# A change to a kernel

A Trainium2 kernel in raw Bass. Each change is traced through the code before it is run; then its result is given, and at the end why.

## The inputs

From the reference program:

~~~python
D_MODEL = 1024
BATCH = 1
SEQ = 256
DEPTH = 1
CHUNK = 64
CONV_WIDTH = 1024
CONV_K = 3
SSM_WIDTH = 512
SSM_GROUP = 16
SSM_GROUPS = SSM_WIDTH // SSM_GROUP
SSM_STATE = 64
DT_MIN = 1e-3
DT_MAX = 1e-1
N_BRANCHES = 2
IN_COLS = 3 * CONV_WIDTH + SSM_WIDTH + N_BRANCHES * D_MODEL
N_EXPERT_GROUPS = 4
EXPERTS_PER_GROUP = 8
N_EXPERTS = N_EXPERT_GROUPS * EXPERTS_PER_GROUP
EXPERT_FF = 512
TOP_K_INNER = 2
EPS = 1e-6
kernel_name = "hybrid_conv_s5_hiermoe_block"
_drawn_inputs = setup_inputs
def setup_inputs(seed: int = 0) -> dict:
    key = jax.random.key(seed)
    ks = jax.random.split(key, 24)
    f32 = jnp.float32
    nrm = lambda k, shape, scale: jax.random.normal(k, shape, f32) * scale
    L_, D = DEPTH, D_MODEL
    G, N, H = SSM_GROUPS, SSM_STATE, SSM_GROUP
    return {
        "x": nrm(ks[0], (BATCH, SEQ, D), 1.0),
        "norm_mix": 1.0 + nrm(ks[1], (L_, D), 0.01),
        "w_in": nrm(ks[2], (L_, D, IN_COLS), D ** -0.5),
        "conv_w": nrm(ks[3], (L_, CONV_K, 1, CONV_WIDTH), CONV_K ** -0.5),
        "conv_b": nrm(ks[4], (L_, CONV_WIDTH), 0.01),
        "w_conv_out": nrm(ks[5], (L_, CONV_WIDTH, D), CONV_WIDTH ** -0.5),
        "ssm_a_re": -0.5 + nrm(ks[6], (L_, G, N), 0.01),
        "ssm_a_im": jnp.pi * jnp.arange(N, dtype=f32)[None, None, :] + nrm(ks[7], (L_, G, N), 0.01),
        "ssm_log_dt": jax.random.uniform(ks[8], (L_, G), f32, math.log(DT_MIN), math.log(DT_MAX)),
        "ssm_b_re": nrm(ks[9], (L_, G, N, H), (2 * H) ** -0.5),
        "ssm_b_im": nrm(ks[10], (L_, G, N, H), (2 * H) ** -0.5),
        "ssm_c_re": nrm(ks[11], (L_, G, H, N), (2 * N) ** -0.5),
        "ssm_c_im": nrm(ks[12], (L_, G, H, N), (2 * N) ** -0.5),
        "ssm_d": nrm(ks[13], (L_, SSM_WIDTH), 1.0),
        "w_glu_a": nrm(ks[14], (L_, SSM_WIDTH, D), SSM_WIDTH ** -0.5),
        "w_glu_b": nrm(ks[15], (L_, SSM_WIDTH, D), SSM_WIDTH ** -0.5),
        "gate_bias": nrm(ks[16], (L_, N_BRANCHES, D), 0.01),
        "w_o": nrm(ks[17], (L_, D, D), D ** -0.5),
        "norm_ffn": 1.0 + nrm(ks[18], (L_, D), 0.01),
        "w_route_group": nrm(ks[19], (L_, D, N_EXPERT_GROUPS), D ** -0.5),
        "b_route_group": nrm(ks[20], (L_, N_EXPERT_GROUPS), 0.01),
        "w_route_expert": nrm(ks[21], (L_, D, N_EXPERTS), D ** -0.5),
        "b_route_expert": nrm(ks[22], (L_, N_EXPERTS), 0.01),
        "w_gate": nrm(jax.random.fold_in(ks[23], 0), (L_, N_EXPERTS, D, EXPERT_FF), D ** -0.5),
        "w_up": nrm(jax.random.fold_in(ks[23], 1), (L_, N_EXPERTS, D, EXPERT_FF), D ** -0.5),
        "w_down": nrm(jax.random.fold_in(ks[23], 2), (L_, N_EXPERTS, EXPERT_FF, D), EXPERT_FF ** -0.5),
        "norm_final": 1.0 + nrm(jax.random.fold_in(ks[23], 3), (D,), 0.01),
    }
def setup_inputs(seed=0):
    import zlib
    import numpy as np
    out = dict(_drawn_inputs(seed))
    spreads = {}
    factors = {'conv_b': 3.541,
     'ssm_a_re': 64.0,
     'ssm_log_dt': 16.452,
     'ssm_b_re': 25.32,
     'ssm_b_im': 17.075,
     'ssm_c_im': 12.059,
     'gate_bias': 8.0,
     'norm_ffn': 2.712,
     'b_route_group': 3.612,
     'b_route_expert': 8.0,
     'norm_final': 34.49,
     'ssm_a_im': 4.196,
     'ssm_c_re': 8.0}
    for name, (base, spread) in spreads.items():
        noise = np.random.default_rng([zlib.crc32(name.encode()), seed]).standard_normal(out[name].shape)
        drawn = base * np.exp(spread * noise) if base else spread * noise
        out[name] = __import__('jax').numpy.asarray(drawn.astype(out[name].dtype))
    for name, factor in factors.items():
        out[name] = (out[name] * factor).astype(out[name].dtype)
    return out
~~~

## The kernel

This version passes the check below. Parts that the changes do not touch are left out, as marked.

~~~python
from contextlib import ExitStack
import concourse.bass as bass
from concourse import mybir
D = 1024
T = 256
P = 128
KD = D // P
TB = T // P
SSM = 512
YB = SSM // P
GROUPS, STATE, GH = 32, 64, 16
ST = GROUPS * STATE // P
NEG, EG, NE = 4, 8, 32
FF = 512
KF = FF // P
EPS = 1e-6
UNIT = 4096
RING = 8
MIX_UNITS = 17
SLOTS = 32
PACK = P // SLOTS
PACKS = NE // PACK
PACK_UNITS = 12
BODY_PACKS = 2
BODY_UNITS = BODY_PACKS * PACK_UNITS
BODIES = PACKS // BODY_PACKS
ROUNDS = T // SLOTS
UNSELECTED = 1.0e4
TWO_PI = 6.283185307179586
PI_HI, PI_MID = 6.28125, 0.0019350051879882812
PI_LO = TWO_PI - PI_HI - PI_MID
ROUNDER = 12582912.0
PI_CLAMP = 3.1415925
EULER = 2.718281828459045
MASKED = -1.0e30
R_GMIX, R_CONVW, R_CONVB, R_GATEB, R_SSMD, R_ARE, R_AIM, N_ROWS = 0, 8, 32, 40, 56, 60, 76, 92
EVEN_BANKS, ODD_BANKS = (0, 1, 4, 5), (2, 3, 6, 7)
N_MAIN = 48
S5_LAG = 2
def mixer_schedule():
    order, step = [], 0
    for g in range(N_MAIN):
        order.append(("main", g))
        if g >= 4 and g % 2 == 0 and step < ST + S5_LAG:
            order.append(("s5", step))
            step += 1
    while step < ST + S5_LAG:
        order.append(("s5", step))
        step += 1
    return order
def block_kernel(nc, x_in, norm_mix, w_in, conv_w, conv_b, w_conv_out, a_re, a_im, log_dt, b_re, b_im,
# ... lines 52 to 56 left out
    ALU = mybir.AluOpType
    ACT = mybir.ActivationFunctionType
    AX = mybir.AxisListType
    SCHEDULE = mixer_schedule()
    ctx = ExitStack()
    with ctx:
        def sb(name, shape, dt=f32):
            return ctx.enter_context(nc.sbuf_tensor(name, shape, dt))
        def sem(name):
            return ctx.enter_context(nc.semaphore(name))
# ... lines 67 to 70 left out
        ident = sb("ident", [P, P])
        ones = sb("ones", [P, P])
        s5c = sb("s5c", [P, 16, ST])
        dt_t = sb("dt_t", [P, ST])
        eul = sb("eul", [P, ST])
        par_i = sb("par_i", [P, 1], i32)
        par = sb("par", [P, 2])
        ptmp = sb("ptmp", [P, 2, ST, 8])
        stat = sb("stat", [P, 12])
        halfneg = sb("halfneg", [P, 2])
        wr = sb("wr", [P, KD, NEG + NE])
        br = sb("br", [P, NEG + NE])
        rs = sb("rs", [P, 16, TB])
        iota = sb("iota", [P, NE])
        slot_no = sb("slot_no", [P, SLOTS])
        member = sb("member", [P, TB, NE], bf16)
        upper16 = sb("upper16", [P, P], bf16)
        ones16 = sb("ones16", [P, P], bf16)
        cnt_f = sb("cnt_f", [P, 1])
        most = sb("most", [P, 1], i32)
        def region(name, n):
            flat = sb(name, [P, n])
            def view(at, *shape):
                size = 1
                for d in shape:
                    size *= d
                assert at + size <= n
                names = "abcd"[:len(shape)]
                form = f"p ({' '.join(names)}) -> p {' '.join(names)}"
                return flat[:, at:at + size].rearrange(form, **dict(zip(names, shape)))
            return view
        x_region = region("x_region", UNIT)
        hT = x_region(TB * D, KD, T)
        x_sb = x_region(0, TB, D)
# ... lines 105 to 130 left out
        g_fin = y_region(0, D)
        conv_region = region("conv_region", 8 * T + 8)
        xs = conv_region(0, 2, T)
        v_sb = conv_region(2 * T, 2, T + 2)
        ct = conv_region(4 * T + 4, 2, T)
        gate = conv_region(6 * T + 4, 2, T)
        rt = conv_region(0, TB, 12, NE)
        sel = conv_region(768, TB, PACK, SLOTS)
        wsel = conv_region(1024, TB, PACK, SLOTS)
        wselT = conv_region(1280, TB, P)
        weight = conv_region(1536, TB, NE)
        rank = conv_region(1600, TB, NE)
        s5_region = region("s5_region", UNIT)
        BT = s5_region(0, YB, 2, P)
        CT = s5_region(1024, 2, YB, P)
# ... lines 146 to 152 left out
        bank = [ctx.enter_context(nc.psum_tensor(f"bank{i}", [P, 512], f32)) for i in range(8)]
# ... lines 154 to 167 left out
        dve_step = sem("dve_step")
# ... lines 169 to 176 left out
        hT_act = sem("hT_act")
        hT_dve = sem("hT_dve")
# ... lines 179 to 212 left out
        wo_psum = sem("wo_psum")
        x2_ready = sem("x2_ready")
        xg_dve = sem("xg_dve")
        xg_pool = sem("xg_pool")
        h2_ready = sem("h2_ready")
        h2T_psum = sem("h2T_psum")
        logits_psum = sem("logits_psum")
        expin_ready = sem("expin_ready")
        exp_ready = sem("exp_ready")
        member_ready = sem("member_ready")
        rank_psum = sem("rank_psum")
        most_ready = sem("most_ready")
        sel_ready = sem("sel_ready")
        wsel_ready = sem("wsel_ready")
# ... lines 227 to 245 left out
        EXTRAS = 3
        order = [(MIX_UNITS + i) % RING for i in range(BODY_UNITS)]
        SLOT_OF = [RING, RING + 1] + order[:RING] + [RING + 2] + order[RING:BODY_UNITS - EXTRAS]
        slots = [(ring[:, i, :], loaded[i]) for i in range(RING)]
        slots += list(zip((extra0, extra1, extra2), extra_in))
        MIX_FILLS = [len(range(i, MIX_UNITS, RING)) for i in range(RING)] + [0] * EXTRAS
        def last_in_slot(v):
            earlier = [w for w in range(v) if SLOT_OF[w] == SLOT_OF[v]]
            later = [w for w in range(BODY_UNITS) if SLOT_OF[w] == SLOT_OF[v]]
            return earlier[-1] if earlier else later[-1] - BODY_UNITS
        def mix_slot(u):
            return ring[:, u % RING, :]
        def mix_loaded(eng, u):
            eng.wait_ge(loaded[u % RING], 16 * (u // RING + 1))
        def w8(u):
            return mix_slot(u).rearrange("p (k n) -> p k n", k=KD)
        def w4(u):
            return mix_slot(u).rearrange("p (k n) -> p k n", k=4)
        U_U, U_XBC, U_CO, U_GA, U_GB, U_GLUB, U_GLUA, U_WO = 0, 1, 7, 9, 11, 13, 14, 15
        def psum_half(i):
            return bank[i // 2][:, (i % 2) * T:(i % 2) * T + T]
        def scaled_half(b, h):
            half = slice(512 * h, 512 * h + 512)
            return (h2[:, b, :, 64 * h:64 * h + 64].rearrange("p k q -> p q k"),
                    x_sb[:, b, half].rearrange("p (q k) -> p q k", k=KD),
                    g_ffn[:, half].rearrange("p (q k) -> p q k", k=KD))
        block = ctx.enter_context(nc.Block())
        @block.sync
        def _(sp):
            def in_cols(c0):
                return w_in[0].rearrange("(k p) n -> p k n", p=P)[:, :, c0:c0 + 512]
# ... lines 277 to 284 left out
            for r, n, src in ((R_GMIX, KD, norm_mix[0]), (R_CONVW, 3 * KD, conv_w[0].rearrange("a b c -> (a b c)")),
                              (R_CONVB, KD, conv_b[0]), (R_GATEB, 2 * KD, gate_bias[0].rearrange("a c -> (a c)")),
                              (R_SSMD, YB, ssm_d[0]), (R_ARE, ST, a_re[0].rearrange("g n -> (g n)")),
                              (R_AIM, ST, a_im[0].rearrange("g n -> (g n)"))):
                sp.dma_start(rows[r:r + n, :], src.rearrange("(r c) -> r c", c=P)).then_inc(rows_in, 16)
            sp.dma_start(logdt_row[:], log_dt[0:1, :]).then_inc(rows_in, 16)
            for u, src in enumerate(sources):
                if u == 1:
                    for i, part in enumerate((b_re, b_im)):
                        sp.dma_start(bld[:, i], part[0].rearrange("(t g) n h -> (g n) t h", g=2)).then_inc(b_in, 16)
                    for i, part in enumerate((c_re, c_im)):
                        sp.dma_start(cld[:, i], part[0].rearrange("(b g) h n -> (g h) b n", g=8)).then_inc(c_in, 16)
                if u == 5:
                    sp.dma_start(wr[:, :, 0:NEG], w_rg[0].rearrange("(p k) n -> p k n", p=P)).then_inc(route_in, 16)
                    sp.dma_start(wr[:, :, NEG:], w_re[0].rearrange("(p k) n -> p k n", p=P)).then_inc(route_in, 16)
                    sp.dma_start(br[:, 0:NEG], b_rg.to_broadcast([P, NEG])).then_inc(route_in, 16)
                    sp.dma_start(br[:, NEG:], b_re_.to_broadcast([P, NE])).then_inc(route_in, 16)
                if u >= RING:
                    sp.wait_ge(units_used, u - RING + 1)
                sp.dma_start(mix_slot(u).rearrange("p (k n) -> p k n", k=src.shape[1]), src).then_inc(loaded[u % RING], 16)
            gate_v = w_gate[0].rearrange("e (p k) n -> p e (k n)", p=P)
            up_v = w_up[0].rearrange("e (p k) n -> p e (k n)", p=P)
            down_v = w_down[0].rearrange("e (p c) n -> p e (c n)", p=P)
            def load_round(bodies_before):
                with sp.Fori(0, BODIES) as it:
                    for v in range(BODY_UNITS):
                        pk, w = v // PACK_UNITS, v % PACK_UNITS
                        dst, landed = slots[SLOT_OF[v]]
                        first = it * (BODY_PACKS * PACK) + pk * PACK
                        last = last_in_slot(v)
                        if SLOT_OF[v] == RING + 2:
                            sp.wait_ge(logits_psum, 1)
                            sp.wait_ge(h2_ready, TB)
                        elif last < 0 and SLOT_OF[v] < RING:
                            sp.wait_ge(units_used, MIX_UNITS - RING + v - 1)
                        sp.wait_ge(expert_units, (bodies_before + it + 1) * BODY_UNITS + (last + 1))
                        if w < 8:
                            view = gate_v if w % 2 == 0 else up_v
                            src = view[:, bass.ds(first, PACK), (w // 2) * 1024:(w // 2 + 1) * 1024]
                        else:
                            src = down_v[:, bass.ds(first, PACK), (w - 8) * D:(w - 7) * D]
                        sp.dma_start(dst.rearrange("p (e n) -> p e n", e=PACK), src).then_inc(landed, 16)
            sp.wait_ge(s_ready, ST)
            sp.wait_ge(q_used, ST)
            load_round(0)
            sp.wait_ge(most_ready, 1)
            most_r = sp.value_load(most[0:1, 0:1], min_val=0, max_val=T)
            with sp.Fori(1, ROUNDS) as rnd:
                with sp.If(most_r > rnd * SLOTS):
                    load_round(rnd * BODIES)
            for b, done in ((1, out_dve), (0, out_act)):
                sp.wait_ge(done, 1)
                sp.dma_start(out[0, b * P:(b + 1) * P, :], x_sb[:, b, :]).then_inc(stored, 16)
            sp.wait_ge(stored, 16 * TB)
        @block.gpsimd
        def _(pool):
            steps = [0]
            def link(ins):
                steps[0] += 1
                ins.then_inc(pool_step, 1)
                pool.wait_ge(pool_step, steps[0])
            nc.gpsimd.memset(halfneg[:], -0.5)
            nc.gpsimd.memset(eul[:], EULER)
            nc.gpsimd.memset(ones[:], 1.0)
            nc.gpsimd.memset(ones16[:], 1.0)
            nc.gpsimd.memset(zb, 0.0)
            nc.gpsimd.memset(v_sb, 0.0)
            nc.gpsimd.memset(lowT[:, 1], 0.0)
            nc.gpsimd.memset(highT[:, 1], 0.0)
            nc.gpsimd.memset(lowT[:, 0], 1.0)
            nc.gpsimd.memset(highT[:, 0], 1.0)
            link(nc.gpsimd.memset(ident[:], 0.0))
            nc.gpsimd.affine_select(out=ident[:], in_=ident[:], compare_op=ALU.not_equal, fill=1.0, base=0,
# ... lines 358 to 362 left out
            nc.gpsimd.iota(slot_no[:], pattern=[[1, SLOTS]], base=0, channel_multiplier=0,
                           allow_small_or_imprecise_dtypes=True).then_inc(slots_moved, 1)
            nc.gpsimd.iota(par_i[:], pattern=[[0, 1]], base=0, channel_multiplier=1).then_inc(consts, 1)
            pool.wait_ge(meansq, 1)
            nc.gpsimd.tensor_tensor(stat[:, 4:6], stat[:, 2:4], halfneg[:], ALU.pow).then_inc(rstd, 1)
            pool.wait_ge(cols_ready, 2)
            nc.gpsimd.tensor_tensor(dt_t[:], eul[:], s5c[:, 0, :], ALU.pow).then_inc(dt_ready, 1)
            pool.wait_ge(expo_ready, 1)
            nc.gpsimd.tensor_tensor(s5c[:, 2, :], eul[:], s5c[:, 1, :], ALU.pow).then_inc(rho_ready, 1)
            pool.wait_ge(powers_ready, 1)
            def rotations(b):
                if b >= 2:
                    pool.wait_ge(rot_used, b - 1)
                lo = [lowT[:, i, 4 * b:4 * b + 4, :].unsqueeze(2).to_broadcast([P, 4, 16, 16]) for i in range(2)]
                hi = [highT[:, i, 4 * b:4 * b + 4, :].unsqueeze(3).to_broadcast([P, 4, 16, 16]) for i in range(2)]
                o = [rot[:, b % 2, i].rearrange("p t (h l) -> p t h l", l=16) for i in range(2)]
                tmp = rtmp.rearrange("p t (h l) -> p t h l", l=16)
                nc.gpsimd.tensor_tensor(o[0], lo[0], hi[0], ALU.mult)
                link(nc.gpsimd.tensor_tensor(tmp, lo[1], hi[1], ALU.mult))
                link(nc.gpsimd.tensor_tensor(o[0], o[0], tmp, ALU.subtract))
                nc.gpsimd.tensor_tensor(o[1], lo[0], hi[1], ALU.mult)
                link(nc.gpsimd.tensor_tensor(tmp, lo[1], hi[0], ALU.mult))
                nc.gpsimd.tensor_tensor(o[1], o[1], tmp, ALU.add).then_inc(rot_ready, 1)
                pool.wait_ge(rot_ready, b + 1)
            def state_sums(t):
                s, sp = s_sb[:, t % 4], sprod[:, t % 2]
                pool.wait_ge(q_ready, t + 1)
                nc.gpsimd.tensor_tensor(s[:, 0, :], s[:, 0, :], sp[:, 1, :], ALU.subtract)
                nc.gpsimd.tensor_tensor(s[:, 1, :], s[:, 1, :], sp[:, 0, :], ALU.add).then_inc(s_ready, 1)
            rotations(0)
            rotations(1)
            for t in range(ST):
                state_sums(t)
                if t % 4 == 3 and t // 4 + 2 < YB:
                    rotations(t // 4 + 2)
            pool.wait_ge(ffn_in, 16)
            for b in range(TB):
                pool.wait_ge(x2_ready, 2 * b + 1)
                nc.gpsimd.tensor_tensor(*scaled_half(b, 0), ALU.mult).then_inc(xg_pool, 1)
            for n in range(2):
                pool.wait_ge(meansq, 2 + n)
                nc.gpsimd.tensor_tensor(stat[:, 4:6], stat[:, 2:4], halfneg[:], ALU.pow).then_inc(rstd, 1)
        @block.scalar
        def _(act):
            steps = [0]
            def link(ins):
                steps[0] += 1
                ins.then_inc(act_step, 1)
                act.wait_ge(act_step, steps[0])
            for b in range(TB):
                act.dma_start(x_sb[:, b, :], x_in[0, b * P:(b + 1) * P, :]).then_inc(x_in_s[b], 16)
            for b in range(TB):
                act.wait_ge(x_in_s[b], 16)
                if b:
                    act.wait_ge(sumsq, b)
                nc.scalar.activation(hT[:, 0:4, :].rearrange("p k t -> p (k t)"), x_sb[:, b, :], ACT.Square, accum_out=stat[:, b:b + 1]).then_inc(sumsq, 1)
            act.wait_ge(cols_psum, 1)
            nc.scalar.activation(cols[:, 0:N_ROWS], bank[0][:, 0:N_ROWS], ACT.Copy).then_inc(cols_ready, 1)
# ... lines 421 to 425 left out
            for k in EVEN_BANKS:
                act.wait_ge(hT_psum, k - k % 2 + 2)
                nc.scalar.activation(hT[:, k, :], psum_half(8 + k), ACT.Copy,
                                     scale=cols[:, R_GMIX + k:R_GMIX + k + 1]).then_inc(hT_act, 1)
            act.wait_ge(angle_ready, 1)
            nc.scalar.activation(s5c[:, 5, :], s5c[:, 4, :], ACT.Sin)
# ... lines 432 to 463 left out
            def s5(t):
                if t >= 6 and (t - 6) % 4 == 0:
                    gelu((t - 6) // 4)
                if t == ST + S5_LAG - 1:
                    gelu(YB - 1)
            def gelu(b):
                act.wait_ge(ypre_ready, b + 1)
                nc.scalar.activation(yT[:, b, :], yT[:, b, :], ACT.Gelu_apprx_tanh).then_inc(y_ready, 1)
# ... lines 472 to 475 left out
            for b in range(TB):
                act.dma_start(x_sb[:, b, :], x_in[0, b * P:(b + 1) * P, :]).then_inc(x_in_s[b], 16)
            act.dma_start(g_ffn, norm_ffn.to_broadcast([P, D])).then_inc(ffn_in, 16)
            act.wait_ge(ga_used, KD)
            for n in range(KD):
# ... lines 481 to 484 left out
            act.wait_ge(glu_psum, 2 * KD)
            act.dma_start(g_fin, norm_final.unsqueeze(0).to_broadcast([P, D])).then_inc(fin_in, 16)
            for b in range(TB):
                act.wait_ge(x2_ready, 2 * (b + 1))
                act.wait_ge(sumsq, 2 + b)
                nc.scalar.activation(y_sb, x_sb[:, b, :], ACT.Square, accum_out=stat[:, b:b + 1]).then_inc(sumsq, 1)
            for k in EVEN_BANKS:
                act.wait_ge(h2T_psum, k - k % 2 + 2)
                nc.scalar.activation(hT[:, k, :], psum_half(8 + k), ACT.Copy).then_inc(hT_act, 1)
            act.wait_ge(h2T_psum, KD)
            act.wait_ge(rstd, 2)
            for b in range(TB):
                nc.scalar.activation(h2[:, b], h2[:, b], ACT.Copy, scale=stat[:, 4 + b:5 + b]).then_inc(h2_ready, 1)
            for n in range(2):
# ... lines 499 to 501 left out
                else:
                    ins = nc.scalar.activation(rs[:, 9, :], rs[:, 8, :], ACT.Exp)
                ins.then_inc(exp_ready, 1)
            def experts(rnd):
                with act.Fori(0, BODIES) as it:
                    for pk in range(BODY_PACKS):
                        done = rnd * PACKS + it * BODY_PACKS + (pk + 1)
                        act.wait_ge(gather_psum, done * 2 - 1)
                        nc.scalar.activation(xT[:, 0:4, :], bank[6][:].rearrange("p (k s) -> p k s", k=4),
                                             ACT.Copy).then_inc(xT_act, 1)
                        act.wait_ge(wselT_psum, done)
                        nc.scalar.activation(wselT, bank[5][:, 0:TB * P].rearrange("p (b t) -> p b t", b=TB),
                                             ACT.Copy).then_inc(wselT_ready, 1)
                        act.wait_ge(up_psum, done)
                        nc.scalar.activation(silu, bank[4][:], ACT.Silu).then_inc(silu_ready, 1)
                        act.wait_ge(actT_psum, done)
                        nc.scalar.activation(actT, bank[4][:].rearrange("p (c s) -> p c s", c=KF),
                                             ACT.Copy).then_inc(actT_ready, 1)
                        act.wait_ge(down_psum, done)
                        nc.scalar.activation(y_sb[:, 0:512], bank[6][:], ACT.Copy).then_inc(y_act, 1)
            experts(0)
            act.wait_ge(most_ready, 1)
            most_r = act.value_load(most[0:1, 0:1], min_val=0, max_val=T)
            with act.Fori(1, ROUNDS) as rnd:
                with act.If(most_r > rnd * SLOTS):
                    experts(rnd)
            act.wait_ge(moe_psum, 1)
            for b in range(TB):
                for h in range(2):
                    i = 2 * b + h
                    if b == 1:
                        act.wait_ge(fg_ready, h + 1)
# ... lines 534 to 536 left out
            act.wait_ge(fg_ready, 4)
            nc.scalar.activation(x_sb[:, 0, :], x_sb[:, 0, :], ACT.Copy, scale=stat[:, 4:5]).then_inc(out_act, 1)
        @block.vector
        def _(dve):
            steps = [0]
            def link(ins):
                steps[0] += 1
                ins.then_inc(dve_step, 1)
                dve.wait_ge(dve_step, steps[0])
            V = nc.vector
            def mean_square():
                V.tensor_scalar(stat[:, 2:4], stat[:, 0:2], 1.0 / D, EPS, ALU.mult, ALU.add).then_inc(meansq, 1)
# ... lines 549 to 551 left out
            for b in range(TB):
                V.tensor_scalar(xn[:, b, :], x_sb[:, b, :], stat[:, 4 + b:5 + b], None, ALU.mult).then_inc(xn_ready, 1)
            dve.wait_ge(cols_ready, 2)
            dve.wait_ge(dt_ready, 1)
            are, aim = cols[:, R_ARE:R_ARE + ST], cols[:, R_AIM:R_AIM + ST]
            def c(i):
                return s5c[:, i, :]
# ... lines 559 to 562 left out
            for part in (PI_HI, PI_MID, PI_LO):
                link(V.scalar_tensor_tensor(c(3), c(7), -part, c(3), ALU.mult, ALU.add))
            V.tensor_scalar(c(4), c(3), PI_CLAMP, -PI_CLAMP, ALU.min, ALU.max).then_inc(angle_ready, 1)
            for k in ODD_BANKS:
                dve.wait_ge(hT_psum, k - k % 2 + 2)
                V.tensor_scalar(hT[:, k, :], psum_half(8 + k), cols[:, R_GMIX + k:R_GMIX + k + 1], None, ALU.mult)\
                    .then_inc(hT_dve, 1)
            dve.wait_ge(consts, 2)
            link(V.tensor_scalar(par_i[:], par_i[:], 4, 1, ALU.logical_shift_right, ALU.bitwise_and))
# ... lines 572 to 609 left out
            def power(i, k, tbl):
                return tbl[:, i, :, k:k + 1]
# ... lines 612 to 646 left out
            def conv(j):
                s = j % 2
                w = [cols[:, R_CONVW + KD * i + j:R_CONVW + KD * i + j + 1] for i in range(3)]
                dve.wait_ge(xs_ready, j + 1)
                dve.wait_ge(xbc_psum, 3 * j + 3)
                link(V.tensor_tensor(v_sb[:, s, 2:T + 2], bank[2 * s + 1][:, T:2 * T], xs[:, s, :], ALU.mult))
                link(V.tensor_scalar(ct[:, 0, :], v_sb[:, s, 2:T + 2], w[2], cols[:, R_CONVB + j:R_CONVB + j + 1],
                                     ALU.mult, ALU.add))
                link(V.scalar_tensor_tensor(ct[:, 1, :], v_sb[:, s, 1:T + 1], w[1], ct[:, 0, :], ALU.mult, ALU.add))
                link(V.scalar_tensor_tensor(ct[:, 0, :], v_sb[:, s, 0:T], w[0], ct[:, 1, :], ALU.mult, ALU.add))
                V.tensor_tensor(z_sb[:, j, :], bank[2 * s + 1][:, 0:T], ct[:, 0, :], ALU.mult).then_inc(z_ready, 1)
                dve.wait_ge(z_ready, j + 1)
# ... lines 659 to 686 left out
            def y_pre(b):
                dve.wait_ge(q_used, 4 * b + 4)
                V.scalar_tensor_tensor(yT[:, b, :], uT[:, b, :], cols[:, R_SSMD + b:R_SSMD + b + 1],
                                       bank[6 + b % 2][:, 0:T], ALU.mult, ALU.add).then_inc(ypre_ready, 1)
            def main(g):
                if g < 24 and g % 3 == 2:
                    conv(g // 3)
                elif 32 <= g < 40:
                    n = g - 32
                    dve.wait_ge(ga_ready, n + 1)
                    V.tensor_tensor(mixed[:, n, :], mixed[:, n, :], gate[:, n % 2, :], ALU.mult).then_inc(ga_used, 1)
            def s5(t):
                if t < ST:
                    s5_step(t)
                if t >= 6 and (t - 6) % 4 == 0:
                    y_pre((t - 6) // 4)
                if t == ST + S5_LAG - 1:
                    y_pre(YB - 1)
# ... lines 705 to 716 left out
            for b in range(TB):
                dve.wait_ge(x_in_s[b], 32)
                for h in range(2):
                    xs_h = x_sb[:, b, 512 * h:512 * h + 512]
                    dve.wait_ge(wo_psum, 2 * b + h + 1)
                    V.tensor_tensor(xs_h, bank[4 + 2 * b + h][:], xs_h, ALU.add).then_inc(x2_ready, 1)
                dve.wait_ge(x2_ready, 2 * b + 2)
                V.tensor_tensor(*scaled_half(b, 1), ALU.mult).then_inc(xg_dve, 1)
            dve.wait_ge(sumsq, 4)
            mean_square()
            for k in ODD_BANKS:
                dve.wait_ge(h2T_psum, k - k % 2 + 2)
                V.tensor_copy(hT[:, k, :], psum_half(8 + k)).then_inc(hT_dve, 1)
            def per_token(ap, n):
                return ap.unsqueeze(2).to_broadcast([P, TB, n])
            def over_tokens(ap, n):
                return ap.unsqueeze(1).to_broadcast([P, TB, n])
            def rcol(i, n=NE):
                return rt[:, :, i, 0:n]
            def first_match(hot, values, best, n, tmp):
                link(V.tensor_tensor(tmp, values, per_token(best, n), ALU.is_equal))
                link(V.scalar_tensor_tensor(tmp, tmp, -64.0, over_tokens(iota[:, 0:n], n), ALU.mult, ALU.add))
                link(V.tensor_reduce(rs[:, 15, :], tmp, AX.X, ALU.min))
                link(V.tensor_tensor(hot, tmp, per_token(rs[:, 15, :], n), ALU.is_equal))
            dve.wait_ge(logits_psum, 1)
            dve.wait_ge(route_in, 64)
            logits = bank[4][:, 0:TB * (NEG + NE)].rearrange("p (b n) -> p b n", b=TB)
            dve.wait_ge(rstd, 2)
            for b in range(TB):
                r = stat[:, 4 + b:5 + b]
                V.scalar_tensor_tensor(rt[:, b, 2, 0:NEG], logits[:, b, 0:NEG], r, br[:, 0:NEG], ALU.mult, ALU.add)
                ins = V.scalar_tensor_tensor(rt[:, b, 3, :], logits[:, b, NEG:], r, br[:, NEG:], ALU.mult, ALU.add)
            link(ins)
            link(V.tensor_reduce(rs[:, 0, :], rcol(2, NEG), AX.X, ALU.max))
            V.tensor_tensor(rcol(0, NEG), rcol(2, NEG), per_token(rs[:, 0, :], NEG), ALU.subtract).then_inc(expin_ready, 1)
            first_match(rcol(4, NEG), rcol(2, NEG), rs[:, 0, :], NEG, rcol(5, NEG))
            link(V.tensor_scalar(rcol(5, NEG), rcol(4, NEG), -MASKED, MASKED, ALU.mult, ALU.add))
# ... lines 754 to 757 left out
            link(ins)
            link(V.tensor_reduce(rs[:, 1, :], rcol(6), AX.X, ALU.max))
            first_match(rcol(7), rcol(6), rs[:, 1, :], NE, rcol(9))
            link(V.scalar_tensor_tensor(rcol(6), rcol(7), 3.0 * MASKED, rcol(6), ALU.mult, ALU.add))
            link(V.tensor_reduce(rs[:, 2, :], rcol(6), AX.X, ALU.max))
            V.tensor_tensor(rs[:, 8, :], rs[:, 2, :], rs[:, 1, :], ALU.subtract).then_inc(expin_ready, 1)
            first_match(rcol(8), rcol(6), rs[:, 2, :], NE, rcol(9))
            V.tensor_tensor(member[:], rcol(7), rcol(8), ALU.add).then_inc(member_ready, 1)
            dve.wait_ge(exp_ready, 2)
            V.tensor_scalar(rs[:, 10, :], rs[:, 9, :], 1.0, None, ALU.add)
            link(V.tensor_reduce(rs[:, 11, :], rcol(1, NEG), AX.X, ALU.add))
            link(V.tensor_tensor(rs[:, 12, :], rs[:, 10, :], rs[:, 11, :], ALU.mult))
            link(V.reciprocal(rs[:, 13, :], rs[:, 12, :]))
            link(V.tensor_tensor(rs[:, 14, :], rs[:, 13, :], rs[:, 9, :], ALU.mult))
            V.tensor_tensor(rcol(9), rcol(7), per_token(rs[:, 13, :], NE), ALU.mult)
            link(V.tensor_tensor(rcol(10), rcol(8), per_token(rs[:, 14, :], NE), ALU.mult))
            V.tensor_tensor(weight, rcol(9), rcol(10), ALU.add)
            link(V.tensor_scalar(rcol(11), member[:], -UNSELECTED, UNSELECTED, ALU.mult, ALU.add))
            dve.wait_ge(rank_psum, 1)
            link(V.tensor_tensor(rank, rcol(11), bank[5][:, 0:2 * NE].rearrange("p (b n) -> p b n", b=TB), ALU.add))
            link(V.tensor_reduce(cnt_f[:], bank[5][:, 2 * NE:3 * NE], AX.X, ALU.max))
            V.tensor_copy(most[:], cnt_f[:]).then_inc(most_ready, 1)
            def experts(rnd):
                with dve.Fori(0, BODIES) as it:
                    for pk in range(BODY_PACKS):
                        done = rnd * PACKS + it * BODY_PACKS + (pk + 1)
                        first = it * (BODY_PACKS * PACK) + pk * PACK
                        shape = [P, TB, PACK, SLOTS]
                        dve.wait_ge(slots_moved, rnd + 1)
                        V.tensor_tensor(sel, slot_no[:].unsqueeze(1).unsqueeze(1).to_broadcast(shape),
                                        rank[:, :, bass.ds(first, PACK)].unsqueeze(3).to_broadcast(shape),
                                        ALU.is_equal).then_inc(sel_ready, 1)
                        dve.wait_ge(sel_ready, done)
                        V.tensor_tensor(wsel, sel,
                                        weight[:, :, bass.ds(first, PACK)].unsqueeze(3).to_broadcast(shape),
                                        ALU.mult).then_inc(wsel_ready, 1)
                        dve.wait_ge(gather_psum, done * 2)
                        V.tensor_copy(xT[:, 4:8, :], bank[7][:].rearrange("p (k s) -> p k s", k=4)).then_inc(xT_dve, 1)
                        dve.wait_ge(silu_ready, done)
                        dve.wait_ge(up_psum, done)
                        V.tensor_tensor(act_sb.rearrange("p c q -> p q c"),
                                        silu.rearrange("p (q c) -> p q c", c=KF),
                                        bank[5][:].rearrange("p (q c) -> p q c", c=KF), ALU.mult).then_inc(act_ready, 1)
                        dve.wait_ge(down_psum, done)
                        V.tensor_copy(y_sb[:, 512:D], bank[7][:]).then_inc(y_dve, 1)
                V.tensor_scalar(slot_no[:], slot_no[:], float(SLOTS), None, ALU.add).then_inc(slots_moved, 1)
            experts(0)
            dve.wait_ge(most_ready, 1)
            most_r = dve.value_load(most[0:1, 0:1], min_val=0, max_val=T)
            with dve.Fori(1, ROUNDS) as rnd:
                with dve.If(most_r > rnd * SLOTS):
                    experts(rnd)
            dve.wait_ge(moe_psum, 1)
            dve.wait_ge(fin_in, 16)
            for n, (b, h) in enumerate(((1, 0), (1, 1), (0, 0), (0, 1))):
                if b == 0:
                    dve.wait_ge(sumsq, 4 + h + 1)
                half = slice(512 * h, 512 * h + 512)
                V.tensor_tensor(x_sb[:, b, half], bank[2 * b + h][:], g_fin[:, half], ALU.mult).then_inc(fg_ready, 1)
            dve.wait_ge(sumsq, 8)
            link(V.tensor_tensor(stat[:, 0:2], stat[:, 6:10:2], stat[:, 7:11:2], ALU.add))
            mean_square()
            dve.wait_ge(rstd, 3)
            V.tensor_scalar(x_sb[:, 1, :], x_sb[:, 1, :], stat[:, 5:6], None, ALU.mult).then_inc(out_dve, 1)
        @block.tensor
        def _(pe):
            pe.sem_inc(expert_units, BODY_UNITS)
            MM = nc.tensor.matmul
            pe.wait_ge(consts, 1)
            pe.wait_ge(rows_in, 16 * 8)
            nc.tensor.transpose(bank[0][:, 0:N_ROWS], rows[:], ident[0:N_ROWS, 0:N_ROWS])
            MM(bank[0][:, 128:128 + GROUPS], ones[0:1, :], logdt_row[:], start=True, stop=True).then_inc(cols_psum, 1)
            for b in range(TB):
                pe.wait_ge(xn_ready, b + 1)
# ... lines 832 to 835 left out
            owed = [0]
            def project(dst, w, n, rhs, done, kn=KD, arrives=None):
                for k in range(kn):
                    if arrives is not None:
                        pe.wait_ge(arrives, k + 1)
                    ins = MM(dst, w[:, k, n * P:(n + 1) * P], rhs[:, k, :], start=k == 0, stop=k == kn - 1)
                    if k == 0 and owed[0]:
                        ins.then_inc(units_used, owed[0])
                        owed[0] = 0
                return ins.then_inc(done, 1)
            mix_loaded(pe, U_U)
            for i, k in enumerate(EVEN_BANKS + ODD_BANKS):
                pe.wait_ge(*((hT_act, i + 1) if i < 4 else (hT_dve, i - 3)))
                ins = MM(psum_half(4), w8(U_U)[:, k, 0:P], hT[:, k, :], start=i == 0, stop=i == KD - 1)
            ins.then_inc(u_psum, 1)
# ... lines 851 to 865 left out
            def main(g):
# ... lines 867 to 887 left out
                elif g < 40:
                    n = g - 32
                    pe.wait_ge(*((ya_ready, n + 5) if n < 4 else (ga_ready, n - 3)))
                    mix_loaded(pe, U_GA + n // 4)
                    project(bank[n % 4][:, 0:T], w8(U_GA + n // 4), n % 4, hT, ga_psum)
                else:
                    n = g - 40
                    pe.wait_ge(*((ga_ready, n + 5) if n < 4 else (gb_ready, n - 3)))
                    mix_loaded(pe, U_GB + n // 4)
                    project(bank[n % 4][:, 0:T], w8(U_GB + n // 4), n % 4, hT, gb_psum)
# ... lines 898 to 931 left out
            def project_out(k):
                pe.wait_ge(mixed_ready, k + 1)
                mix_loaded(pe, U_WO + k // 4)
                for b in range(TB):
                    for h in range(2):
                        ins = MM(bank[4 + 2 * b + h][:], mixed[:, k, b * P:(b + 1) * P],
                                 w4(U_WO + k // 4)[:, k % 4, 512 * h:512 * h + 512], start=k == 0, stop=k == KD - 1)
                        if k == KD - 1:
                            ins.then_inc(wo_psum, 1)
# ... lines 941 to 950 left out
                    pe.sem_inc(units_used, 3)
                if n >= 1:
                    project_out(n - 1)
            project_out(KD - 1)
            pe.wait_ge(wo_psum, 2 * TB)
            pe.sem_inc(units_used, 1)
            for b in range(TB):
                for h in range(2):
                    pe.wait_ge(x2_ready, 2 * b + h + 1)
                    MM(bank[2 * b + h][:], ident[:], x_sb[:, b, 512 * h:512 * h + 512], start=True, stop=True)
            for b in range(TB):
                pe.wait_ge(xg_pool, b + 1)
                pe.wait_ge(xg_dve, b + 1)
                for k in range(KD):
                    ins = nc.tensor.transpose(psum_half(8 + k)[:, b * P:(b + 1) * P], h2[:, b, k, :], ident[:])
                    if b == TB - 1:
                        ins.then_inc(h2T_psum, 1)
            pe.wait_ge(hT_act, KD)
            pe.wait_ge(hT_dve, KD)
            pe.wait_ge(route_in, 64)
            for b in range(TB):
                n = NEG + NE
                for k in range(KD):
                    ins = MM(bank[4][:, b * n:(b + 1) * n], hT[:, k, b * P:(b + 1) * P], wr[:, k, :],
                             start=k == 0, stop=k == KD - 1)
            ins.then_inc(logits_psum, 1)
            pe.wait_ge(member_ready, 1)
            MM(bank[5][:, 0:NE], upper16[:], member[:, 0, :], start=True, stop=True)
            MM(bank[5][:, NE:2 * NE], ones16[:], member[:, 0, :], start=True, stop=False)
            MM(bank[5][:, NE:2 * NE], upper16[:], member[:, 1, :], start=False, stop=True)
            MM(bank[5][:, 2 * NE:3 * NE], ones16[:], member[:, 0, :], start=True, stop=False)
            MM(bank[5][:, 2 * NE:3 * NE], ones16[:], member[:, 1, :], start=False, stop=True).then_inc(rank_psum, 1)
            def experts(rnd):
                with pe.Fori(0, BODIES) as it:
                    for pk in range(BODY_PACKS):
                        expert_pack(rnd, it, pk)
            def expert_pack(rnd, it, pk):
                done = rnd * PACKS + it * BODY_PACKS + (pk + 1)
                def unit(w):
                    v = pk * PACK_UNITS + w
                    slot = SLOT_OF[v]
                    dst, landed = slots[slot]
                    fills = (rnd * BODIES + it) * SLOT_OF.count(slot) + (MIX_FILLS[slot] + SLOT_OF[:v + 1].count(slot))
                    pe.wait_ge(landed, fills * 16)
                    return dst.rearrange("p (e n) -> p e n", e=PACK)
# ... lines 996 to 1048 left out
                for b in range(TB):
                    for h in range(2):
                        MM(bank[2 * b + h][:], wselT[:, b, :], y_sb[:, 512 * h:512 * h + 512],
                           start=False, stop=True, skip_group_check=True)
            experts(0)
            pe.wait_ge(most_ready, 1)
            most_r = pe.value_load(most[0:1, 0:1], min_val=0, max_val=T)
            with pe.Fori(1, ROUNDS) as rnd:
                with pe.If(most_r > rnd * SLOTS):
                    experts(rnd)
            MM(bank[4][:, 0:4], ident[:], ident[:, 0:4], start=True, stop=True).then_inc(moe_psum, 1)
_INS = ["x", "norm_mix", "w_in", "conv_w", "conv_b", "w_conv_out", "ssm_a_re", "ssm_a_im", "ssm_log_dt",
        "ssm_b_re", "ssm_b_im", "ssm_c_re", "ssm_c_im", "ssm_d", "w_glu_a", "w_glu_b", "gate_bias", "w_o",
        "norm_ffn", "w_route_group", "b_route_group", "w_route_expert", "b_route_expert", "w_gate", "w_up",
        "w_down", "norm_final"]
def kernel(**inputs):
    import numpy as np
    import concourse.bacc as bacc
    from concourse.bass_utils import run_bass_kernel_spmd
    nc = bacc.Bacc("TRN2", target_bir_lowering=False, num_devices=1, dynamic_dma_scratch_size=1024)
    arrays, args = {}, []
    for name in _INS:
        a = np.ascontiguousarray(inputs[name])
        arrays[f"in_{name}"] = a
        args.append(nc.dram_tensor(f"in_{name}", a.shape, mybir.dt.from_np(a.dtype), kind="ExternalInput").ap())
    args.append(nc.dram_tensor("out_dram", (1, T, D), mybir.dt.float32, kind="ExternalOutput").ap())
# ... lines 1075 to 1078 left out
~~~

## The check

Each version is built for the chip and then run in the instruction-level simulator with its race detector on. The run must end, and the outputs must be finite and agree with the reference within bounds. A version can fail by a data race, a semaphore race, a deadlock, NaN or inf, wrong values, a read of memory that it has not written, or a refusal by the build. The simulator fills memory that was never written with NaN and refuses most reads of bytes that still belong to an earlier tile.

## Change 1, to the kernel above

~~~diff
--- before.py
+++ after.py
@@ -36,6 +36,7 @@
 R_GMIX, R_CONVW, R_CONVB, R_GATEB, R_SSMD, R_ARE, R_AIM, N_ROWS = 0, 8, 32, 40, 56, 60, 76, 92
 EVEN_BANKS, ODD_BANKS = (0, 1, 4, 5), (2, 3, 6, 7)
 N_MAIN = 48
+N_LOGITS = NEG + NE
 S5_LAG = 2
 def mixer_schedule():
     order, step = [], 0
@@ -78,6 +79,7 @@
         ptmp = sb("ptmp", [P, 2, ST, 8])
         stat = sb("stat", [P, 12])
         halfneg = sb("halfneg", [P, 2])
+        minus_one = sb("minus_one", [P, TB])
         wr = sb("wr", [P, KD, NEG + NE])
         br = sb("br", [P, NEG + NE])
         rs = sb("rs", [P, 16, TB])
@@ -135,6 +137,7 @@
         ct = conv_region(4 * T + 4, 2, T)
         gate = conv_region(6 * T + 4, 2, T)
         rt = conv_region(0, TB, 12, NE)
+        lgT = conv_region(768, T)[0:N_LOGITS, :]
         sel = conv_region(768, TB, PACK, SLOTS)
         wsel = conv_region(1024, TB, PACK, SLOTS)
         wselT = conv_region(1280, TB, P)
@@ -216,7 +219,12 @@
         xg_pool = sem("xg_pool")
         h2_ready = sem("h2_ready")
         h2T_psum = sem("h2T_psum")
+        lgT_psum = sem("lgT_psum")
+        lgT_ready = sem("lgT_ready")
         logits_psum = sem("logits_psum")
+        residual_psum = sem("residual_psum")
+        group_sum = sem("group_sum")
+        weight_ready = sem("weight_ready")
         expin_ready = sem("expin_ready")
         exp_ready = sem("exp_ready")
         member_ready = sem("member_ready")
@@ -313,7 +321,7 @@
                         first = it * (BODY_PACKS * PACK) + pk * PACK
                         last = last_in_slot(v)
                         if SLOT_OF[v] == RING + 2:
-                            sp.wait_ge(logits_psum, 1)
+                            sp.wait_ge(residual_psum, 1)
                             sp.wait_ge(h2_ready, TB)
                         elif last < 0 and SLOT_OF[v] < RING:
                             sp.wait_ge(units_used, MIX_UNITS - RING + v - 1)
@@ -329,9 +337,10 @@
             load_round(0)
             sp.wait_ge(most_ready, 1)
             most_r = sp.value_load(most[0:1, 0:1], min_val=0, max_val=T)
-            with sp.Fori(1, ROUNDS) as rnd:
-                with sp.If(most_r > rnd * SLOTS):
-                    load_round(rnd * BODIES)
+            with sp.If(most_r > SLOTS):
+                with sp.Fori(1, ROUNDS) as rnd:
+                    with sp.If(most_r > rnd * SLOTS):
+                        load_round(rnd * BODIES)
             for b, done in ((1, out_dve), (0, out_act)):
                 sp.wait_ge(done, 1)
                 sp.dma_start(out[0, b * P:(b + 1) * P, :], x_sb[:, b, :]).then_inc(stored, 16)
@@ -344,6 +353,7 @@
                 ins.then_inc(pool_step, 1)
                 pool.wait_ge(pool_step, steps[0])
             nc.gpsimd.memset(halfneg[:], -0.5)
+            nc.gpsimd.memset(minus_one[:], -1.0)
             nc.gpsimd.memset(eul[:], EULER)
             nc.gpsimd.memset(ones[:], 1.0)
             nc.gpsimd.memset(ones16[:], 1.0)
@@ -395,11 +405,24 @@
                 state_sums(t)
                 if t % 4 == 3 and t // 4 + 2 < YB:
                     rotations(t // 4 + 2)
+            def route_weights():
+                pool.wait_ge(exp_ready, 2)
+                link(nc.gpsimd.tensor_scalar(rs[:, 10, :], rs[:, 9, :], 1.0, None, ALU.add))
+                pool.wait_ge(group_sum, 1)
+                link(nc.gpsimd.tensor_tensor(rs[:, 12, :], rs[:, 10, :], rs[:, 11, :], ALU.mult))
+                link(nc.gpsimd.tensor_tensor(rs[:, 13, :], rs[:, 12, :], minus_one[:], ALU.pow))
+                link(nc.gpsimd.tensor_tensor(rs[:, 14, :], rs[:, 13, :], rs[:, 9, :], ALU.mult))
+                pool.wait_ge(member_ready, 1)
+                nc.gpsimd.tensor_tensor(rt[:, :, 9, :], rt[:, :, 7, :], rs[:, 13, :].unsqueeze(2).to_broadcast([P, TB, NE]), ALU.mult)
+                link(nc.gpsimd.tensor_tensor(rt[:, :, 10, :], rt[:, :, 8, :], rs[:, 14, :].unsqueeze(2).to_broadcast([P, TB, NE]), ALU.mult))
+                nc.gpsimd.tensor_tensor(weight, rt[:, :, 9, :], rt[:, :, 10, :], ALU.add).then_inc(weight_ready, 1)
             pool.wait_ge(ffn_in, 16)
             for b in range(TB):
                 pool.wait_ge(x2_ready, 2 * b + 1)
                 nc.gpsimd.tensor_tensor(*scaled_half(b, 0), ALU.mult).then_inc(xg_pool, 1)
             for n in range(2):
+                if n == 1:
+                    route_weights()
                 pool.wait_ge(meansq, 2 + n)
                 nc.gpsimd.tensor_tensor(stat[:, 4:6], stat[:, 2:4], halfneg[:], ALU.pow).then_inc(rstd, 1)
         @block.scalar
@@ -522,9 +545,10 @@
             experts(0)
             act.wait_ge(most_ready, 1)
             most_r = act.value_load(most[0:1, 0:1], min_val=0, max_val=T)
-            with act.Fori(1, ROUNDS) as rnd:
-                with act.If(most_r > rnd * SLOTS):
-                    experts(rnd)
+            with act.If(most_r > SLOTS):
+                with act.Fori(1, ROUNDS) as rnd:
+                    with act.If(most_r > rnd * SLOTS):
+                        experts(rnd)
             act.wait_ge(moe_psum, 1)
             for b in range(TB):
                 for h in range(2):
@@ -738,9 +762,11 @@
                 link(V.scalar_tensor_tensor(tmp, tmp, -64.0, over_tokens(iota[:, 0:n], n), ALU.mult, ALU.add))
                 link(V.tensor_reduce(rs[:, 15, :], tmp, AX.X, ALU.min))
                 link(V.tensor_tensor(hot, tmp, per_token(rs[:, 15, :], n), ALU.is_equal))
+            dve.wait_ge(lgT_psum, 1)
+            V.tensor_copy(lgT, bank[4][0:N_LOGITS, 0:T]).then_inc(lgT_ready, 1)
             dve.wait_ge(logits_psum, 1)
             dve.wait_ge(route_in, 64)
-            logits = bank[4][:, 0:TB * (NEG + NE)].rearrange("p (b n) -> p b n", b=TB)
+            logits = bank[4][:, T:T + TB * N_LOGITS].rearrange("p (b n) -> p b n", b=TB)
             dve.wait_ge(rstd, 2)
             for b in range(TB):
                 r = stat[:, 4 + b:5 + b]
@@ -763,18 +789,12 @@
             V.tensor_tensor(rs[:, 8, :], rs[:, 2, :], rs[:, 1, :], ALU.subtract).then_inc(expin_ready, 1)
             first_match(rcol(8), rcol(6), rs[:, 2, :], NE, rcol(9))
             V.tensor_tensor(member[:], rcol(7), rcol(8), ALU.add).then_inc(member_ready, 1)
-            dve.wait_ge(exp_ready, 2)
-            V.tensor_scalar(rs[:, 10, :], rs[:, 9, :], 1.0, None, ALU.add)
-            link(V.tensor_reduce(rs[:, 11, :], rcol(1, NEG), AX.X, ALU.add))
-            link(V.tensor_tensor(rs[:, 12, :], rs[:, 10, :], rs[:, 11, :], ALU.mult))
-            link(V.reciprocal(rs[:, 13, :], rs[:, 12, :]))
-            link(V.tensor_tensor(rs[:, 14, :], rs[:, 13, :], rs[:, 9, :], ALU.mult))
-            V.tensor_tensor(rcol(9), rcol(7), per_token(rs[:, 13, :], NE), ALU.mult)
-            link(V.tensor_tensor(rcol(10), rcol(8), per_token(rs[:, 14, :], NE), ALU.mult))
-            V.tensor_tensor(weight, rcol(9), rcol(10), ALU.add)
+            dve.wait_ge(exp_ready, 1)
+            V.tensor_reduce(rs[:, 11, :], rcol(1, NEG), AX.X, ALU.add).then_inc(group_sum, 1)
+            dve.wait_ge(member_ready, 1)
             link(V.tensor_scalar(rcol(11), member[:], -UNSELECTED, UNSELECTED, ALU.mult, ALU.add))
             dve.wait_ge(rank_psum, 1)
-            link(V.tensor_tensor(rank, rcol(11), bank[5][:, 0:2 * NE].rearrange("p (b n) -> p b n", b=TB), ALU.add))
+            V.tensor_tensor(rank, rcol(11), bank[5][:, 0:2 * NE].rearrange("p (b n) -> p b n", b=TB), ALU.add)
             link(V.tensor_reduce(cnt_f[:], bank[5][:, 2 * NE:3 * NE], AX.X, ALU.max))
             V.tensor_copy(most[:], cnt_f[:]).then_inc(most_ready, 1)
             def experts(rnd):
@@ -788,6 +808,7 @@
                                         rank[:, :, bass.ds(first, PACK)].unsqueeze(3).to_broadcast(shape),
                                         ALU.is_equal).then_inc(sel_ready, 1)
                         dve.wait_ge(sel_ready, done)
+                        dve.wait_ge(weight_ready, 1)
                         V.tensor_tensor(wsel, sel,
                                         weight[:, :, bass.ds(first, PACK)].unsqueeze(3).to_broadcast(shape),
                                         ALU.mult).then_inc(wsel_ready, 1)
@@ -804,9 +825,10 @@
             experts(0)
             dve.wait_ge(most_ready, 1)
             most_r = dve.value_load(most[0:1, 0:1], min_val=0, max_val=T)
-            with dve.Fori(1, ROUNDS) as rnd:
-                with dve.If(most_r > rnd * SLOTS):
-                    experts(rnd)
+            with dve.If(most_r > SLOTS):
+                with dve.Fori(1, ROUNDS) as rnd:
+                    with dve.If(most_r > rnd * SLOTS):
+                        experts(rnd)
             dve.wait_ge(moe_psum, 1)
             dve.wait_ge(fin_in, 16)
             for n, (b, h) in enumerate(((1, 0), (1, 1), (0, 0), (0, 1))):
@@ -954,32 +976,44 @@
             project_out(KD - 1)
             pe.wait_ge(wo_psum, 2 * TB)
             pe.sem_inc(units_used, 1)
-            for b in range(TB):
-                for h in range(2):
-                    pe.wait_ge(x2_ready, 2 * b + h + 1)
-                    MM(bank[2 * b + h][:], ident[:], x_sb[:, b, 512 * h:512 * h + 512], start=True, stop=True)
+            def keep_clock(n):
+                for _ in range(n):
+                    MM(bank[7][:, 0:P], ident[:], ident[:], start=True, stop=True)
             for b in range(TB):
                 pe.wait_ge(xg_pool, b + 1)
                 pe.wait_ge(xg_dve, b + 1)
                 for k in range(KD):
+                    if b == 0 and k % 2 == 0:
+                        pe.wait_ge(x2_ready, k // 2 + 1)
                     ins = nc.tensor.transpose(psum_half(8 + k)[:, b * P:(b + 1) * P], h2[:, b, k, :], ident[:])
                     if b == TB - 1:
                         ins.then_inc(h2T_psum, 1)
-            pe.wait_ge(hT_act, KD)
-            pe.wait_ge(hT_dve, KD)
             pe.wait_ge(route_in, 64)
-            for b in range(TB):
-                n = NEG + NE
-                for k in range(KD):
-                    ins = MM(bank[4][:, b * n:(b + 1) * n], hT[:, k, b * P:(b + 1) * P], wr[:, k, :],
-                             start=k == 0, stop=k == KD - 1)
-            ins.then_inc(logits_psum, 1)
+            for k in range(KD):
+                if k in EVEN_BANKS:
+                    pe.wait_ge(hT_act, 4 + max(2, EVEN_BANKS.index(k) + 1))
+                else:
+                    pe.wait_ge(hT_dve, 4 + ODD_BANKS.index(k) + 1)
+                ins = MM(bank[4][0:N_LOGITS, 0:T], wr[:, k, :], hT[:, k, :], start=k == 0, stop=k == KD - 1)
+            ins.then_inc(lgT_psum, 1)
+            for b in range(TB):
+                for h in range(2):
+                    ins = MM(bank[2 * b + h][:], ident[:], x_sb[:, b, 512 * h:512 * h + 512], start=True, stop=True)
+                    if (b, h) == (0, 0):
+                        pe.wait_ge(lgT_ready, 1)
+                        for c in range(TB):
+                            ins = nc.tensor.transpose(bank[4][:, T + c * N_LOGITS:T + (c + 1) * N_LOGITS],
+                                                      lgT[:, c * P:(c + 1) * P], ident[0:N_LOGITS, 0:N_LOGITS])
+                        ins.then_inc(logits_psum, 1)
+            ins.then_inc(residual_psum, 1)
+            keep_clock(14)
             pe.wait_ge(member_ready, 1)
             MM(bank[5][:, 0:NE], upper16[:], member[:, 0, :], start=True, stop=True)
             MM(bank[5][:, NE:2 * NE], ones16[:], member[:, 0, :], start=True, stop=False)
             MM(bank[5][:, NE:2 * NE], upper16[:], member[:, 1, :], start=False, stop=True)
             MM(bank[5][:, 2 * NE:3 * NE], ones16[:], member[:, 0, :], start=True, stop=False)
             MM(bank[5][:, 2 * NE:3 * NE], ones16[:], member[:, 1, :], start=False, stop=True).then_inc(rank_psum, 1)
+            keep_clock(7)
             def experts(rnd):
                 with pe.Fori(0, BODIES) as it:
                     for pk in range(BODY_PACKS):
@@ -1053,9 +1087,10 @@
             experts(0)
             pe.wait_ge(most_ready, 1)
             most_r = pe.value_load(most[0:1, 0:1], min_val=0, max_val=T)
-            with pe.Fori(1, ROUNDS) as rnd:
-                with pe.If(most_r > rnd * SLOTS):
-                    experts(rnd)
+            with pe.If(most_r > SLOTS):
+                with pe.Fori(1, ROUNDS) as rnd:
+                    with pe.If(most_r > rnd * SLOTS):
+                        experts(rnd)
             MM(bank[4][:, 0:4], ident[:], ident[:, 0:4], start=True, stop=True).then_inc(moe_psum, 1)
 _INS = ["x", "norm_mix", "w_in", "conv_w", "conv_b", "w_conv_out", "ssm_a_re", "ssm_a_im", "ssm_log_dt",
         "ssm_b_re", "ssm_b_im", "ssm_c_re", "ssm_c_im", "ssm_d", "w_glu_a", "w_glu_b", "gate_bias", "w_o",
~~~

### Trace

1. The hunks, in order.
   - The constant `N_LOGITS` = 36.
   - `minus_one` [P, 2] in SBUF.
   - The view `lgT`, conv_region 768..1024, partitions 0..35.
   - Five semaphores: `lgT_psum`, `lgT_ready`, `residual_psum`, `group_sum`, `weight_ready`.
   - SP waits on `residual_psum` instead of `logits_psum` for slot RING + 2.
   - SP, ACT, DVE and PE wrap the later rounds in `If(most_r > SLOTS)`.
   - Pool gains a memset and `route_weights()`, which touches rs rows 9 to 14, rt rows 7 to 10 and `weight`.
   - DVE copies `lgT` out of bank 4, reads logits at columns 256..327, drops the weight arithmetic and one `link`, and waits on `weight_ready` in `experts`.
   - PE moves the residual matmuls, computes transposed logits, transposes them back, and adds `keep_clock` on bank 7.

2. Transposes of h2 now come before the residual matmuls. They write `psum_half(8 + k)`, bank 4 + k//2. Those banks held the `project_out` results that DVE reads in the `x2_ready` adds: bank 4, 5, 6, 7 for counts 1, 2, 3, 4. Does a b = 0 transpose overwrite unread data? The waits at k = 0, 2, 4, 6 ask for 1, 2, 3, 4. k = 4 (bank 6) waits for 3, and k = 6 (bank 7) for 4. Each bank is guarded by its own reader.

3. The residual matmuls lost `pe.wait_ge(x2_ready, 2 * b + h + 1)`. They read x_sb and write banks 0..3. The k = 6 wait has already required x2_ready 4 on the same queue, so both halves of both token blocks are written. They formerly started after count 1, so banks 0..3 are only touched later than before. No later printed compute instruction before the final section writes x_sb, and SP's load into slot RING + 2 waits for `residual_psum`.

4. Transposed logits: `MM(bank[4][0:N_LOGITS, 0:T], wr[:, k, :], hT[:, k, :], ...)`. Shapes: lhsT [128, 36], rhs [128, 256], output [36, 256], 1 KiB in one bank. Bank 4 also holds transposes k = 0 and 1, in both halves; can the first matmul collide with ACT reading the second half? For k = 0 the wait is hT_act >= 4 + max(2, 1) = 6. The first phase gave 4, so 6 means both k = 0 and k = 1 have been copied out.
   - k = 2 and 3 wait hT_dve 5 and 6, k = 6 and 7 wait 7 and 8, k = 4 and 5 wait hT_act 7 and 8. These match the order in which each engine writes hT.
   - While PE writes bank 4, ACT may read bank 6 and DVE banks 5 and 7. No bank is shared.

5. Round trip. DVE waits `lgT_psum`, copies bank 4 rows 0..35 to `lgT` and increments `lgT_ready`. PE issues the (0,0) residual into bank 0, waits `lgT_ready` 1, then transposes into bank 4 columns 256..291 and 292..327 with `ident[0:36, 0:36]`. Input [36, 128], output [128, 36]. DVE reads after `logits_psum`. PE then writes banks 1, 2, 3 and 7, never bank 4, so the DVE read does not meet a PE write. The Trainium skill's PSUM page says a `first_mm` clears bits, not data, over the bank, and nothing accumulates in bank 4 here. Token order: column c*128 + p goes to block c, partition p, as `logits[:, b]` expects. Values equal the old products.

6. Are the bytes of `lgT` free? v_sb spans 512..1028, read and written by DVE in `conv`, where each of these instructions is linked, so DVE has long waited for them. rt ends at 2 * 12 * 32 = 768. sel starts at 768 and overlaps: DVE writes sel only after waiting `logits_psum`, which the last PE read of lgT increments. That overlap is ordered.

7. `keep_clock` writes bank[7][:, 0:128]. DVE's last read of bank 7 before it is the copy of k = 6, 7, and PE waited hT_dve 8 for the k = 7 matmul. The next user is the expert code on PE itself (expert_pack is partly left out). DVE first reads bank 7 after `gather_psum`. Both batches, 14 and 7, precede that. During the second batch DVE reads bank 5 only.

8. Bits of banks 0..3. The accumulating matmuls with `start=False` rely on the residual matmuls having set them. `start=True` still runs once per bank, before `experts(0)`, and no added instruction uses banks 0..3. Nothing changes there.

9. SP's `residual_psum` is incremented by the last residual, after the lgT matmuls and transposes on the same queue. Matmuls complete in program order per the Trainium skill's TensorE page, so it covers the hT, wr and x_sb reads that `logits_psum` covered. Can SP deadlock? The only wait placed among the residuals is the one on DVE's `lgT_ready`; ahead of it stand PE's earlier waits on the same queue (such as `xg_pool`, `route_in`, `hT_act` and `hT_dve`), and DVE waits, among others, on PE and on sumsq 4 from ACT. None of these needs an expert unit.

10. Pool's `route_weights`. It runs after rstd 2 (n = 0) and before meansq 3 (n = 1). DVE raises meansq 3 after the experts, and the experts need `weight_ready`, which precedes that wait on Pool. No cycle.
    - rs[9]: exp_ready 2. rs[11]: `group_sum` from DVE after exp_ready 1, enough for rt row 1, because ACT produces it first.
    - rs[10], 12, 13, 14 are each linked. `minus_one` is set near Pool's start, ahead of many linked waits.
    - rt row 9 was DVE's `tmp` in `first_match(rcol(8), ...)`. Pool waits `member_ready`, incremented by a later DVE instruction after linked reads. Rows 7 and 8 are linked too.
    - The row 9 multiply has no link but the row 10 one has. Each core works through its queue in order on its own partitions, so completion of the second implies the first.

11. Pool operands are all SBUF, never PSUM. `pow` by -1 replaces reciprocal of (1 + e) times a sum of exponentials, at least 1, so it is finite. The weight bytes 1536..1600 overlap the tails of ct and gate, whose DVE reads precede `member_ready`.

12. DVE's `rank` loses its `link`. Its next readers are `sel` in `experts`. The following `cnt_f` reduce is linked and `most` follows. Does the wait cover rank? DVE is strict FIFO, and the linked reduce increments `dve_step` on completion after rank, so the wait orders rank before sel. The earlier form of `weight`, followed by a linked op, had this shape too, but the closing fact here is the wait itself.

13. The dropped exp_ready 2 wait on DVE: rs[8], read by ACT, and rs[9] are not rewritten by DVE. rt row 0, read by the first Exp, is not rewritten either. `rcol(11)` reads member after `member_ready` 1. `weight_ready` is raised once and waited at 1 in every body, never cleared, so each trip passes.

14. Nested `If` and `Fori`. With most_r <= 32, all of rounds 1..7 are skipped, exactly as each inner If would do. With 33 or more the old loop runs. All four engines test the same `most` cell after `most_ready`. Semaphore targets depend on `rnd`, unchanged. Whether the builder objects to a loop inside an If is not shown, though a loop inside an If already existed, since `experts(rnd)` holds a Fori.

15. Weighing: no fault found. The riskiest new access is the lgT matmul overwriting bank 4, closed by `4 + max(2, ...)`. Next is sel over lgT, closed by `logits_psum`. The forecast is a pass; the remaining doubt lies in unprinted aliases and the added control flow.

Verdict before the run: it passes the check (chance of passing: 86 in 100).

### Result

The version passed the check.

## Why change 1 passed

A near version failed with a data race:

~~~text
RaceCondition: Single-core race (core 0)
READ(member) without proper synchronization with prior op WRITE(member) which is DVE instruction #362, but this READ is only synchronized with DVE instructions through #361.
Prior Instruction I-1574 : DVE TensorTensor wait:S[dve_step]>=163 out=[dt.bfloat16@member_set:[[64, 128], [1, 64]]] in=[dt.float32@conv_region_set+224:[[2056, 128], [384, 2], [1, 32]], dt.float32@conv_region_set+256:[[2056, 128], [384, 2], [1, 32]]] op=AluOpType.add  update:S[member_ready]++1
[cut]
~~~

From that version to this one:

~~~diff
--- before.py
+++ after.py
@@ -792,4 +792,5 @@
             dve.wait_ge(exp_ready, 1)
             V.tensor_reduce(rs[:, 11, :], rcol(1, NEG), AX.X, ALU.add).then_inc(group_sum, 1)
+            dve.wait_ge(member_ready, 1)
             link(V.tensor_scalar(rcol(11), member[:], -UNSELECTED, UNSELECTED, ALU.mult, ALU.add))
             dve.wait_ge(rank_psum, 1)
~~~

The change removes DVE's linked weight arithmetic, which stood between the write of `member` and its read in `rcol(11)`. In the original, waits such as `link(V.reciprocal(...))` followed the write on the same queue and so also covered it. What remains between them is `V.tensor_reduce(rs[:, 11, :], ...).then_inc(group_sum, 1)`, on whose semaphore DVE does not wait. `dve.wait_ge(exp_ready, 1)` is met by ACT from an earlier `expin_ready`.

`dve.wait_ge(member_ready, 1)` restores the order. The near version lacks exactly this line. Its message names the write of `member` as DVE instruction #362, incrementing `member_ready`, with the reader ordered only through #361. The cut message does not name the reader, but the repair does: the added wait stands directly before `V.tensor_scalar(rcol(11), member[:], ...)`, and the other printed readers of `member`, PE's rank matmuls, already wait on `member_ready`.

The deciding rule comes from the message and the repair together: a read on the same engine needs a wait or an explicit drain that covers the write. The Trainium skill's VectorE page agrees that a same-engine read-after-write is not safe by itself, but it measured that one intervening DVE op removes the staleness, and the reduce is such an op. Harm on a chip from the near version is therefore doubtful, and not run.

The trace in hindsight. The forecast was right. Step 13 closes the decisive read in a clause, "`rcol(11)` reads member after `member_ready` 1", without saying that the removed links had protected it; step 1 omits the added wait, and step 15 ranks another access as riskiest.

Step 5, "PE then writes banks 1, 2, 3 and 7, never bank 4": PE also writes bank 5 for the ranks, bank 4 in the experts (ACT reads it there after `up_psum`) and bank 4 again at the end in `MM(bank[4][:, 0:4]`; PE's wait on `member_ready` orders all of these after DVE's logits reads.

Step 11, "the tails of ct and gate": `weight` at 1536..1600 covers the last 4 elements of ct (1028..1540) and the first 60 of gate (1540..2052).

The result settles step 14's doubt about a loop inside an If. Steps 7 and 10 leaned on partly unprinted lines.

To carry over. When linked instructions are moved from one engine to another, list the later reads on the old engine that those waits covered as a side effect, and check that each still has a wait or an explicit drain that covers the write.
